# Two-layer transformer trunk with self-attention, cross-attention and gated feed-forward

A Trainium2 kernel in Tile, and a series of changes to it. Each change is traced through the code, then its result is given.

The kernel runs 256 tokens of width 1024 through two layers, each a `mixer` (self-attention), a `cross` block over a memory and an `ffn`, and ends with a row-wise normalisation. Weight blocks are loaded from HBM into `raw`, and ScalarE and VectorE split them into F32R parts `hi` and `lo`; three matmuls per 128-row slice of the contraction (hi·hi, hi·lo, lo·hi) accumulate in PSUM. The eight PSUM banks are divided into three `acc`, four `sc` and one `po` slots, while the residual `h` stays in SBUF, in transposed form until the last `ffn`. TensorE instructions keep the order in which the code writes them under `manual_schedule`, and dependencies between engines are derived from the accesses to each tile. In layer 1 the last projection accumulates onto the residual, which `nc.scalar.copy` places in four PSUM banks.

## The inputs

The reference program's inputs, by name, type and shape:

~~~text
x: float32 [1, 256, 1024]
mem: float32 [1, 256, 1024]
positions: int32 [1, 256]
norm_mix_g: float32 [2, 1024]
norm_xa_g: float32 [2, 1024]
norm_mem_g: float32 [2, 1024]
norm_ffn_g: float32 [2, 1024]
ab_w_in: float32 [1, 1024, 3072]
ab_w_out: float32 [1, 1024, 1024]
fox_w_in: float32 [1, 1024, 3088]
fox_b_f: float32 [1, 16]
fox_w_out: float32 [1, 1024, 1024]
xa_w_q: float32 [2, 1024, 256]
xa_w_kv: float32 [2, 1024, 512]
xa_w_out: float32 [2, 256, 1024]
ffn_w_up: float32 [2, 1024, 5632]
ffn_conv_w: float32 [2, 3, 5632]
ffn_conv_b: float32 [2, 5632]
ffn_w_down: float32 [2, 2816, 1024]
final_norm_g: float32 [1024]
~~~

## The kernel

This version passes the check below.

~~~python
from contextlib import ExitStack
import numpy as np
import concourse.bass as bass
import concourse.tile as tile
from concourse import mybir
from concourse._compat import with_exitstack
F32 = mybir.dt.float32
F32R = mybir.dt.float32r
BF16 = mybir.dt.bfloat16
I32 = mybir.dt.int32
AF = mybir.ActivationFunctionType
ALU = mybir.AluOpType
AX = mybir.AxisListType
P = 128
T = 256
D = 1024
KD = D // P
DH = 64
DFF = 2816
KF = DFF // P
BLK = 1024
WARM = 9
RAW = 4
LATER = -200
VISITS = ((2, 5, 8, 10, 13, 16, 18, 21, 23, 24), (6, 9, 11, 14, 16, 19, 21, 24, 26, 27))
EPS = 1e-6
SCALE = DH ** -0.5
MASKED = -1e30
G_MIX, G_XA, G_MEM, G_FFN = 0, 16, 32, 48
C_CONV = 64
C_BF = C_CONV + 2 * 4 * 2 * KF
C_FREQ = C_BF + 1
C_SIGN = C_FREQ + DH // 2
N_SMALL = C_SIGN + 1
PAD_SMALL = (2048 - 128 - 32) // 4
K_ID, K_ONE, K_TRI, K_NONE, K_MASK = 0, 128, 256, 384, 512
N_CONST = 512 + 128 + 384
DOWN = ((0, 8), (8, 15), (15, 22))
TWO_PI = 6.283185307179586
MAGIC = 12582912.0
def _pieces():
    rest, out = TWO_PI, []
    for bits in (8, 8, 8, 24):
        e = int(np.floor(np.log2(rest)))
        q = 2.0 ** (e - bits + 1)
        c = float(np.floor(rest / q) * q)
        out.append(c)
        rest -= c
    return out
class Block:
    def __init__(self, hi, lo):
        self.hi = hi
        self.lo = lo
@with_exitstack
def trunk(ctx: ExitStack, tc: tile.TileContext, a: dict, out: bass.AP):
    nc = tc.nc
    pool = lambda name, bufs=1, **kw: ctx.enter_context(tc.tile_pool(name=name, bufs=bufs, **kw))
    cst = pool("cst")
    def shift(n):
        pool(f"shift{len(shifts)}").tile([P, n // 4], F32, name=f"shift{len(shifts)}")
        shifts.append(n)
    shifts = []
    wraw = pool("wraw", 7)
    act = pool("act", 1)
    parts = pool("parts", 1)
    qkv = pool("qkv", 1)
    xin = pool("xin", 1)
    shift(64)
    wsp = pool("wsp", 5)
    tmp = pool("tmp", 2)
    tiny = pool("tiny", 2)
    far = pool("far", 1, space=bass.MemoryType.DRAM)
    psA = pool("psA", 3, space=bass.MemoryType.PSUM)
    psS = pool("psS", 4, space=bass.MemoryType.PSUM)
    psO = pool("psO", 1, space=bass.MemoryType.PSUM)
    NX, NG, NP, NB = 8, 16, 12, 10
    def bank(pl, tag, width=512):
        return pl.tile([P, 512], F32, tag=tag, name=tag)[:, :width]
    def accA():
        return bank(psA, "acc", T)
    def accS():
        return bank(psS, "sc", T)
    def order(later, earlier):
        tc.add_manual_dep(later.ins, earlier.ins.name,
                          mybir.DependencyInfo(mybir.DependencyClass.NoSync, mybir.DependencyReason.DATA),
                          reason="order")
    fences = []
    def fence(skip, on_act, on_dve):
        fences.append([skip, on_act, on_dve])
    def block(src, cols=BLK, pieces=2):
        raw = wraw.tile([P, BLK], F32, tag="raw", name="raw")
        hi = wsp.tile([P, BLK], F32R, tag="whi", name="whi")
        lo = wsp.tile([P, BLK], F32R, tag="wlo", name="wlo")
        nc.sync.dma_start(raw[:, :cols], src)
        step = cols // pieces
        for c in range(0, cols, step):
            s = slice(c, c + step)
            i = nc.scalar.activation(hi[:, s], raw[:, s], AF.Copy)
            j = nc.vector.tensor_sub(lo[:, s], raw[:, s], hi[:, s].bitcast(F32))
            for skip, on_act, on_dve in fences:
                if -4 < skip <= 0:
                    if on_act:
                        order(i, on_act)
                    order(j, on_dve)
        for f in fences:
            f[0] -= 1
        return Block(hi, lo)
    hall = act.tile([P, KD * T], F32, tag="h0", name="h0")
    h = [hall[:, k * T:(k + 1) * T] for k in range(KD)]
    small = cst.tile([P, PAD_SMALL], F32, name="small")
    half = cst.tile([P, 2], F32, name="half")
    const = cst.tile([P, N_CONST], F32, name="const")
    first = [wraw.tile([P, BLK], F32, tag="raw", name="raw") for _ in range(KD // 2)]
    nc.scalar.dma_start(small[:, :C_CONV], a["small"][:, :C_CONV])
    nc.scalar.preload_act_table_set("natural_log_exp_and_others")
    for k in range(KD):
        if k < 4:
            nc.sync.dma_start(h[k], a["x"][:, k * T:(k + 1) * T])
        elif k % 2 == 0:
            nc.sync.dma_start(hall[:, k * T:(k + 2) * T], a["x"][:, k * T:(k + 2) * T])
        nc.sync.dma_start(first[k // 2][:, (k % 2) * 4 * P:(k % 2 + 1) * 4 * P], a["ab_first"][k])
    ident = const[:, K_ID:K_ID + P]
    signs = cst.tile([P, 2 * P], F32R, name="signs")
    tri, negones = signs[:, :P], signs[:, P:]
    ones = const[:, K_ONE:K_ONE + P]
    nc.gpsimd.memset(half, -0.5)
    cmask = const[:, K_MASK + P:K_MASK + P + 384]
    masks = cst.tile([P, 4 * P], BF16, name="masks")
    identb, strict, causal = (masks[:, i * P:(i + 1) * P] for i in range(3))
    def late_constants():
        nc.sync.dma_start(const[:, T:], a["const"][:, T:])
        nc.sync.dma_start(small[:, C_CONV:N_SMALL], a["small"][:, C_CONV:])
        nc.vector.tensor_copy(signs, const[:, K_TRI:K_TRI + 2 * P])
        nc.vector.tensor_copy(identb, ident)
        nc.vector.tensor_copy(masks[:, P:3 * P], const[:, K_MASK:K_MASK + 2 * P])
    def col(c):
        return small[:, c:c + 1]
    def split_ps(ps, hi, lo):
        nc.scalar.activation(hi, ps, AF.Copy)
        nc.vector.tensor_sub(lo, ps, hi.bitcast(F32))
    def split_scaled(src, g, hi, lo):
        return (nc.scalar.activation(hi, src, AF.Copy, scale=g),
                nc.vector.scalar_tensor_tensor(lo, src, g, hi.bitcast(F32), op0=ALU.mult, op1=ALU.subtract))
    def act_pair(tag, bufs):
        return (xin.tile([P, T], F32R, tag=tag + "h", name=tag + "h", bufs=bufs),
                xin.tile([P, T], F32R, tag=tag + "l", name=tag + "l", bufs=bufs))
    class Normed:
        def __init__(self, src, g0, tag, bufs, skip=None):
            self.src, self.g0, self.tag, self.bufs, self.skip = src, g0, tag, bufs, skip
            self.res = []
        def step(self):
            k = len(self.res)
            self.res.append(act_pair(self.tag, self.bufs))
            i = split_scaled(self.src[k], col(self.g0 + k), *self.res[k])
            if k == KD - 1 and self.skip is not None:
                fence(self.skip, *i)
    def first_split():
        bs, res = [], []
        for k in range(KD):
            s = slice((k % 2) * 4 * P, (k % 2 + 1) * 4 * P)
            if k % 2 == 0:
                bs.append(Block(wsp.tile([P, BLK], F32R, tag="whi", name="whi"),
                                wsp.tile([P, BLK], F32R, tag="wlo", name="wlo")))
            b, raw = bs[-1], first[k // 2]
            res.append(act_pair("x", NX))
            nc.scalar.activation(b.hi[:, s], raw[:, s], AF.Copy)
            split_scaled(h[k], col(G_MIX + k), *res[k])
            nc.vector.tensor_sub(b.lo[:, s], raw[:, s], b.hi[:, s].bitcast(F32))
        return bs, res
    def warm_up():
        w = tmp.tile([P, 512], BF16, tag="rt", name="warm", bufs=2)
        nc.vector.memset(w, 0.0)
        ps = bank(psA, "acc")
        for _ in range(WARM):
            nc.tensor.matmul(ps, w[:, :P], w, start=True, stop=True)
    def turns(ps, n):
        for i in range(n):
            c = slice(i % 2 * P, (i % 2 + 1) * P)
            nc.tensor.transpose(ps[:, c], ident, ident)
    def pace():
        turns(bank(psO, "po", T), 6)
    class Stats:
        def __init__(self, keep="", one=False):
            self.n, self.keep, self.one = 0, keep, one
            self.acc = self.row = self.col = self.ssq = self.ps = None
        def add(self, t):
            sq = tmp.tile([P, T], F32, tag="sq", name="sq", bufs=3)
            nc.scalar.activation(sq, t, AF.Square)
            self.n += 1
            if self.n == KD and not self.one:
                self.parts = [self.acc, sq]
            else:
                if self.acc is not None:
                    nc.gpsimd.tensor_tensor(sq, sq, self.acc, op=ALU.add)
                self.acc = sq
                self.parts = [sq]
        def rows(self, src):
            both = tiny.tile([P, 4], F32, tag="ssq", name="ssq")
            for t in range(2):
                raw = wraw.tile([P, BLK], F32, tag="raw", name="raw")
                nc.sync.dma_start(raw, src[t])
                for i in range(2):
                    x = raw[:, i * D // 2:(i + 1) * D // 2]
                    s = both[:, 2 * i + t:2 * i + t + 1]
                    if i:
                        nc.vector.tensor_tensor_reduce(x, x, x, 1.0, 0.0, op0=ALU.mult, op1=ALU.add, accum_out=s)
                    else:
                        nc.scalar.activation(x, x, AF.Square, accum_out=s)
            self.ssq = both[:, 0:2]
            nc.vector.tensor_add(self.ssq, self.ssq, both[:, 2:4])
        def sums(self):
            if self.ssq is None:
                ps = self.ps = bank(psA, "acc")
                for t in range(2):
                    for i, p in enumerate(self.parts):
                        nc.tensor.matmul(ps[:, 2 * t:2 * t + 1], p[:, t * P:(t + 1) * P], ones[:, 0:1], start=i == 0,
                                         stop=i == len(self.parts) - 1)
            ms = tiny.tile([P, 2], F32, tag="ms", name="ms")
            nc.vector.tensor_scalar(ms, ps[:, 0:4:2] if self.ssq is None else self.ssq, 1.0 / D, EPS, op0=ALU.mult,
                                    op1=ALU.add)
            bufs = 1 if self.keep else 2
            self.col = tiny.tile([P, 2], F32, tag="rcol" + self.keep, name="rcol", bufs=bufs)
            nc.gpsimd.tensor_tensor(self.col, ms, half, op=ALU.pow)
        def spread(self, ps=None, idle=0):
            ps = ps or self.ps
            turns(ps[:, T:], idle)
            for t in range(2):
                nc.tensor.transpose(ps[:, t * P:(t + 1) * P], self.col[:, t:t + 1].broadcast_to([P, P]), ident)
            bufs = 1 if self.keep else 2
            self.row = act.tile([P, T], F32, tag="rrow" + self.keep, name="rrow", bufs=bufs)
            nc.scalar.copy(self.row, ps[:, :T])
    def proj(b, off, xs, ps, first=True, last=True, m=P, hooks={}, skip=False):
        n = 0
        for k, (xh, xl) in enumerate(xs):
            s = slice(off + k * m, off + k * m + m)
            end = last and k == len(xs) - 1
            for w, x in ((b.hi, xh), (b.hi, xl), (b.lo, xh)):
                nc.tensor.matmul(ps[:m], w[:, s], x, start=first and n == 0, stop=skip or end and w is b.lo,
                                 skip_group_check=skip)
                n += 1
                if n in hooks:
                    hooks[n]()
        return ps
    fw = cst.tile([P, KD, 32], F32, name="fw")
    def gate_weights():
        nc.sync.dma_start(fw, a["fox_f"])
        g = small[:, G_MIX + KD:G_MIX + 2 * KD]
        order(nc.vector.tensor_tensor(fw, fw, g.unsqueeze(2).broadcast_to([P, KD, 32]), op=ALU.mult), evacuated[0])
    def gates(ps):
        for k in range(KD):
            j = 32 * (k % 4)
            nc.tensor.matmul(ps[j:j + 32], fw[:, k], h[k], start=k < 4, stop=k > 3, skip_group_check=True)
        return ps
    def proj_nat(bs, xs, t, ps, hooks={}):
        s = slice(t * P, (t + 1) * P)
        n = 0
        for k, (xh, xl) in enumerate(xs):
            b = bs[k // 4]
            w = slice((k % 4) * T, (k % 4 + 1) * T)
            for x, y in ((xh, b.hi), (xh, b.lo), (xl, b.hi)):
                nc.tensor.matmul(ps, x[:, s], y[:, w], start=n == 0, stop=n == 3 * KD - 1)
                n += 1
                if n in hooks:
                    hooks[n]()
        return ps
    evacuated = []
    def evac_row(ps, st, name, scaled, skip=None):
        x = parts.tile([P, T], F32, tag="part", name=name, bufs=NP)
        if scaled:
            i = nc.vector.scalar_tensor_tensor(x, ps, SCALE, st.row, op0=ALU.mult, op1=ALU.mult)
        else:
            i = nc.vector.tensor_mul(x, ps, st.row)
        evacuated[:] = [i]
        if skip is not None:
            fence(skip, None, i)
        return x
    def evac_col(ps, st, t, tag, bufs):
        x = qkv.tile([P, T], F32, tag=tag, name=tag, bufs=bufs)
        nc.scalar.activation(x, ps, AF.Copy, scale=st.col[:, t:t + 1])
        return x
    def part():
        return parts.tile([P, T], F32R, tag="part", name="part", bufs=NP)
    HALF = (slice(0, DH), slice(DH, P))
    ADD = dict(start=False, stop=True, skip_group_check=True)
    class Stick:
        def __init__(self, i, q, k):
            self.q, self.k = q[HALF[i]], k[HALF[i]]
        def products(self):
            z = self.z = bank(psS, "sc", 384)
            q, k = self.q, self.k
            nc.tensor.matmul(z[:, 0:T], k[:, 0:P], q, start=True, stop=True, skip_group_check=True)
            yield
            nc.tensor.matmul(z[:, T:384], k[:, P:T], q[:, P:T], **ADD)
            yield
            for c in (0, T):
                nc.tensor.matmul(z[:, c:c + P], identb, strict, **ADD)
        def scores(self):
            z = self.z
            e = tmp.tile([P, 384], F32, tag="s1", name="s1", bufs=2)
            nc.scalar.activation(e, z, AF.Abs)
            nc.scalar.activation(e, e, AF.Exp, scale=-1.0)
            nc.scalar.activation(e, e, AF.Ln, bias=1.0)
            nc.vector.scalar_tensor_tensor(e, z, 0.0, e, op0=ALU.max, op1=ALU.add)
            self.sp = [tmp.tile([P, 384], F32R, tag="s2", name="s2", bufs=4) for _ in range(2)]
            self.last = nc.scalar.activation(self.sp[0], e, AF.Copy)
            nc.vector.tensor_sub(self.sp[1], e, self.sp[0].bitcast(F32))
        def weigh(self):
            z = self.z
            for sp in self.sp:
                nc.tensor.matmul(z[:, 0:T], tri, sp[:, 0:T], **ADD)
                nc.tensor.matmul(z[:, T:384], tri, sp[:, T:384], **ADD)
            for sp in self.sp:
                nc.tensor.matmul(z[:, P:T], negones, sp[:, T:384], **ADD)
            self.pt = tmp.tile([P, 384], F32, tag="pt", name="pt", bufs=3)
            nc.scalar.activation(self.pt, z, AF.Exp)
    class Soft:
        def __init__(self, i, q, k, decay=None):
            self.q, self.k, self.decay = q[HALF[i]], k[HALF[i]], decay
        CUT = ((slice(P, 384), slice(P, T), T), (slice(0, P), slice(0, P), P))
        def products(self):
            s = self.s = bank(psS, "sc", 384)
            q, k = self.q, self.k
            for i, (c, qs, n) in enumerate(self.CUT):
                nc.tensor.matmul(s[:, c], q[:, qs], k[:, 0:n], start=i == 0, stop=True, skip_group_check=True)
                yield
            if self.decay is not None:
                for c in (0, T):
                    nc.tensor.matmul(s[:, c:c + P], identb, causal, **ADD)
        def scores(self):
            s, cut = self.s, self.CUT
            mx = tiny.tile([P, 2], F32, tag="mx", name="mx", bufs=3)
            sm = tiny.tile([P, 2], F32, tag="sm", name="sm", bufs=3)
            p = self.p = tmp.tile([P, 384], F32, tag="s2", name="s2", bufs=4)
            for i, (c, _, n) in enumerate(cut):
                if self.decay is None:
                    other, op = cmask[:, c], ALU.add
                else:
                    other, op = self.decay[:, 0:n], ALU.subtract
                nc.vector.tensor_tensor_reduce(p[:, c], s[:, c], other, 1.0, -3.0e38, op0=op, op1=ALU.max,
                                               accum_out=mx[:, i:i + 1])
            nc.vector.tensor_scalar(mx, mx, -1.0, None, op0=ALU.mult)
            for i, (c, _, _) in enumerate(cut):
                nc.scalar.activation(p[:, c], p[:, c], AF.Exp, bias=mx[:, i:i + 1], accum_out=sm[:, i:i + 1])
            nc.vector.reciprocal(sm, sm)
            for i, (c, _, _) in enumerate(cut):
                nc.vector.tensor_scalar(p[:, c], p[:, c], sm[:, i:i + 1], None, op0=ALU.mult)
        def weigh(self):
            for c in (0, P, T):
                nc.tensor.transpose(self.s[:, c:c + P], self.p[:, c:c + P], ident)
            self.pt = tmp.tile([P, 384], F32, tag="pt", name="pt", bufs=3)
            nc.scalar.copy(self.pt, self.s)
    def both_products(heads):
        steps = [hd.products() for hd in heads]
        while steps:
            steps = [i for i in steps if next(i, i) is not i]
    def heads_out(heads, v, vc):
        po = bank(psO, "po", T)
        for m, (q, c) in enumerate(((slice(0, T), slice(0, T)), (slice(P, T), slice(T, 384)))):
            for i, hd in enumerate(heads):
                nc.tensor.matmul(po[i * DH:(i + 1) * DH, q], v[m][:, vc + i * DH:vc + (i + 1) * DH], hd.pt[:, c],
                                 start=m == 0, stop=m == 1)
        pr = act_pair("g", NG)
        split_ps(po, *pr)
        return pr
    sin = cst.tile([P, T], F32, name="sin")
    cos = cst.tile([P, T], F32, name="cos")
    def rope_angles():
        f = lambda n, dt=F32: xin.tile([P, T], dt, tag="gh", name=n, bufs=NG)[:, :DH]
        pi, ang, kk, kh = f("ri", I32)[:, :2], f("ra"), f("rk"), f("rh")
        pf = kk[:, :2]
        nc.sync.dma_start(pi, a["positions"])
        eng = nc.vector
        yield
        eng.tensor_copy(pf, pi)
        for t in range(2):
            eng.tensor_scalar(ang[:, t * DH // 2:(t + 1) * DH // 2], small[:, C_FREQ:C_SIGN], pf[:, t:t + 1], None,
                              op0=ALU.mult)
        for parts in (True, False):
            yield
            eng.tensor_scalar(kk, ang, 1.0 / TWO_PI, MAGIC, op0=ALU.mult, op1=ALU.add)
            eng.tensor_scalar(kk, kk, -MAGIC, None, op0=ALU.add)
            if parts:
                eng.tensor_scalar(kh, kk, MAGIC * 2048.0, -MAGIC * 2048.0, op0=ALU.add, op1=ALU.add)
                eng.tensor_tensor(kk, kk, kh, op=ALU.subtract)
            for c in _pieces():
                yield
                for n in (kh, kk) if parts else (kk,):
                    eng.scalar_tensor_tensor(ang, n, -c, ang, op0=ALU.mult, op1=ALU.add)
        yield
        pi_f = float(np.nextafter(np.float32(np.pi), np.float32(0)))
        eng.tensor_scalar(ang, ang, pi_f, -pi_f, op0=ALU.min, op1=ALU.max)
        angles.append(ang)
    angles = []
    def rope_sines(prev):
        s = tmp.tile([P, 2, 2, 4, DH // 2], F32, tag="wide", name="rs", bufs=5)
        for i, scale in enumerate((1.0, 0.5)):
            for t in range(2):
                x = angles[0][:, t * DH // 2:(t + 1) * DH // 2]
                prev, last = nc.scalar.activation(s[:, i, t], x.unsqueeze(1).broadcast_to([P, 4, DH // 2]), AF.Sin,
                                                  scale=scale), prev
                order(prev, last)
        order(nc.scalar.preload_act_table_set("natural_log_exp_and_others"), prev)
        angles.append(s)
    def rope_tables():
        ps = bank(psA, "acc")
        for i in range(4):
            nc.tensor.transpose(ps[:, i * P:(i + 1) * P], angles[1][:, i // 2, i % 2].rearrange("p a f -> p (a f)"),
                                ident)
        nc.scalar.activation(sin, ps[:, :T], AF.Copy, scale=small[:, C_SIGN:C_SIGN + 1])
        nc.scalar.activation(cos, ps[:, T:], AF.Square)
        nc.vector.tensor_scalar(cos, cos, -2.0, 1.0, op0=ALU.mult, op1=ALU.add)
    def swap(x):
        r = parts.tile([P, T], F32, tag="part", name="turned", bufs=NP)
        for i in range(4):
            nc.sync.dma_start(r[i * 32:i * 32 + 32], x[(i ^ 1) * 32:(i ^ 1) * 32 + 32])
        return r
    def rope(x, r):
        nc.gpsimd.tensor_tensor(x, x, cos, op=ALU.mult)
        order(nc.vector.tensor_mul(r, r, sin), evacuated[0])
        nc.vector.tensor_add(x, x, r)
    def decay_rows(ps, st):
        f = lambda n: xin.tile([P, T], F32, tag="gh", name=n, bufs=NG)[:16]
        x, e, u, w, one, c = (f(f"f{n}") for n in "xeuw1c")
        nc.gpsimd.memset(one, 1.0)
        nc.scalar.copy(x, ps[:16])
        for j in (32, 64, 96):
            nc.vector.tensor_add(x, ps[j:j + 16], x)
        nc.vector.tensor_mul(x, x, st.row[:16])
        nc.vector.tensor_scalar(x, x, small[:16, C_BF:C_BF + 1], None, op0=ALU.add)
        i = nc.scalar.activation(e, x, AF.Abs)
        ahead = nc.scalar.preload_act_table_set("natural_log_exp_and_others")
        order(ahead, i)
        order(nc.scalar.activation(e, e, AF.Exp, scale=-1.0), ahead)
        nc.vector.tensor_scalar(u, e, 1.0, None, op0=ALU.add)
        nc.scalar.activation(w, u, AF.Ln)
        nc.vector.scalar_tensor_tensor(u, u, -1.0, e, op0=ALU.add, op1=ALU.subtract)
        nc.vector.tensor_sub(w, w, u)
        nc.vector.scalar_tensor_tensor(x, x, 0.0, w, op0=ALU.min, op1=ALU.subtract)
        nc.vector.tensor_tensor_scan(c, one, x, 0.0, op0=ALU.mult, op1=ALU.add)
        kept = far.tile([16, T], F32, name="decay")
        nc.sync.dma_start(kept, c)
        def rows(hd):
            r = qkv.tile([P, T], F32, tag="bc", name="bc", bufs=NB)
            nc.sync.dma_start(r, kept[hd].partition_broadcast(P))
            return r
        return rows
    def residual(j, ps, stats, nxt):
        nc.vector.tensor_add(h[j], ps, h[j])
        nxt.step()
        stats.add(h[j])
    class Pipe:
        def __init__(self):
            self.due = []
            self.now = 0
        def at(self, delay, fn):
            self.due.append((self.now + delay, fn))
        def tick(self):
            self.now += 1
            run = [d for d in self.due if d[0] <= self.now]
            self.due = [d for d in self.due if d[0] > self.now]
            for _, fn in run:
                fn()
    mem = Stats("m")
    blocks = cst.tile([P, KD * T], F32, name="mem")
    mem2 = [blocks[:, k * 2 * T:(k + 1) * 2 * T] for k in range(KD // 2)]
    memT = [blocks[:, k * T:(k + 1) * T] for k in range(KD)]
    def mixer(layer, st, xs):
        if layer == 0:
            b0, xs = first_split()
        w, w_out = (a["ab_in"], a["ab_out"]) if layer == 0 else (a["fox_in"], a["fox_out"])
        pipe = Pipe()
        outs = [None] * 8
        decay = None
        pairs, turned = [None] * 8, [None] * 8
        heads = [None] * 8
        def launch(pr, q, k, v):
            pairs[pr] = q, k, v, [decay and decay(2 * pr + i) for i in range(2)]
            if layer == 0 and pr > 3:
                for x, r, d in ((q, turned[pr][0], 1), (k, turned[pr][1], 2)):
                    pipe.at(d + (pr < 7), lambda x=x, r=r: rope(x, r))
        def visit(n):
            if n >= 2:
                outs[n - 2] = heads_out(heads[n - 2], pairs[n - 2][2], (n % 2) * P)
            if n < 8:
                q, k, _, rows = pairs[n]
                heads[n] = [Stick(i, q, k) if layer == 0 and n < 4 else Soft(i, q, k, rows[i]) for i in range(2)]
                both_products(heads[n])
            if layer == 0 and n == 5:
                mem.spread(accA())
            if 1 <= n < 9:
                for hd in heads[n - 1]:
                    hd.weigh()
            if layer == 0 and n == 2:
                rope_tables()
            if n < 8:
                for hd in heads[n]:
                    hd.scores()
            if layer == 0 and n == 4:
                mem.sums()
            if layer == 0 and n == 1:
                pipe.at(1, lambda: rope_sines(heads[1][1].last))
        for n, step in enumerate(VISITS[layer]):
            pipe.at(step, lambda n=n: visit(n))
        for g in range(4):
            def pair(i, hooks=({}, {})):
                wi = w[6 * g + 4 * i:6 * g + 4 * i + 2]
                q = early if layer == 0 and g == 1 and i == 0 else proj(block(wi[0]), 0, xs, accA(), hooks=hooks[0])
                if hooks[0]:
                    return q, lambda: proj(block(wi[1]), 0, xs, accA(), hooks=hooks[1])
                q = evac_row(q, st, "q", True)
                turn = layer == 0 and g > 1
                if turn:
                    turned[2 * g + i] = [swap(q)]
                pipe.tick()
                k = evac_row(proj(b[3] if layer == 0 and g == 1 and i == 0 else block(wi[1]), 0, xs, accA()), st, "k", False)
                if turn:
                    turned[2 * g + i].append(swap(k))
                pipe.tick()
                return q, k
            if g == 0 and layer == 0:
                accs = [accS() for _ in range(4)]
                for n, (xh, xl) in enumerate(xs):
                    b, o = b0[n // 2], (n % 2) * 4 * P
                    for wt, x in ((b.hi, xh), (b.hi, xl), (b.lo, xh)):
                        for i, ps in enumerate(accs):
                            start = n == 0 and wt is b.hi and x is xh
                            nc.tensor.matmul(ps, wt[:, o + i * P:o + (i + 1) * P], x, start=start,
                                             stop=n == KD - 1 and wt is b.lo)
                b = [block(w[i], pieces=1) for i in (2, 3, 6)]
                nc.sync.dma_start(const[:, :T], a["const"][:, :T])
                st.rows(a["xt"])
                b.append(block(w[7]))
                st.sums()
                pv = [proj_nat(b, xs, t, accA()) for t in range(2)]
                early = proj(b[2], 0, xs, accA(), hooks={9: lambda: st.spread(bank(psO, "po"))})
                late_constants()
                v = [evac_col(ps, st, t, "v", 6) for t, ps in enumerate(pv)]
                for i in range(2):
                    q, k = (evac_row(accs[2 * i + j], st, "qk"[j], j == 0) for j in range(2))
                    launch(i, q, k, v)
                steps = rope_angles()
                next(steps)
                for i in range(12):
                    pipe.at(1 + i // 3, lambda: next(steps, None))
                continue
            elif g == 0:
                f = bank(psO, "po", T)
                def rates():
                    gates(f)
                    st.sums()
                q, more = pair(0, ({20: rates}, {15: lambda: st.spread(idle=2)}))
                k = more()
                q, k = evac_row(q, st, "q", True), evac_row(k, st, "k", False)
                decay = decay_rows(f, st)
            else:
                q, k = pair(0)
            if layer == 0 and g == 2:
                mem.rows(a["memt"])
                for i in range(KD // 2):
                    nc.sync.dma_start(mem2[i], a["mem"][:, i * 2 * T:(i + 1) * 2 * T])
            if g == 2:
                ms = Normed(memT, G_MEM + 8 * layer, "g", NG)
                for i in range(KD):
                    pipe.at(3 + i, ms.step)
            v = []
            launch(2 * g, q, k, v)
            b = [block(w[6 * g + 2]), block(w[6 * g + 3])]
            for t in range(2):
                v.append(evac_col(proj_nat(b, xs, t, (accA if g else accS)()), st, t, "v", 6))
                pipe.tick()
            q, k = pair(1)
            launch(2 * g + 1, q, k, v)
        ms = ms.res
        assert len(ms) == KD
        ks = mem_keys(layer, ms, pipe)
        nst, nxt = Stats(one=True), Normed(h, G_XA + 8 * layer, "x", NX, 2)
        open_ = []
        j = 0
        while j < 4:
            b = block(w_out[j])
            n = min(7, sum(o is not None for o in outs))
            open_.append((j, b, n, proj(b, 0, outs[:n], (accA, accA, accS, accS)[j](), last=False)))
            j += 1
            pipe.tick()
        assert not pipe.due
        for i, b, n, ps in open_:
            if n < 7:
                proj(b, n * P, outs[n:7], ps, first=False, last=False)
        for i, b, n, ps in open_:
            proj(b, 7 * P, outs[7:], ps, first=False)
            residual(i, ps, nst, nxt)
        for i in range(j, KD):
            residual(i, proj(block(w_out[i]), 0, outs, (accA, accA, accS, accS)[i % 4]()), nst, nxt)
        return nst, nxt.res, ms, ks
    def mem_keys(layer, ms, pipe):
        ks = []
        for i in range(2):
            ks.append(evac_row(proj(block(a["xa_k"][layer, i]), 0, ms, accA()), mem, "mk", False))
            pipe.tick()
        return ks
    class Cross:
        def __init__(self, i, q, k):
            self.q, self.k = q[HALF[i]], k[HALF[i]]
        def products(self):
            s = self.s = bank(psS, "sc")
            for t in range(2):
                nc.tensor.matmul(s[:, t * T:(t + 1) * T], self.q[:, t * P:(t + 1) * P], self.k, start=t == 0,
                                 stop=True, skip_group_check=True)
                yield
        def scores(self):
            s = self.s
            mx = tiny.tile([P, 2], F32, tag="mx", name="mx", bufs=3)
            sm = tiny.tile([P, 2], F32, tag="sm", name="sm", bufs=3)
            nc.vector.tensor_reduce(mx, s.rearrange("p (t m) -> p t m", t=2), AX.X, ALU.max, negate=True)
            p = self.p = tmp.tile([P, 512], F32, tag="wide", name="xp", bufs=5)
            cut = [slice(t * T, (t + 1) * T) for t in range(2)]
            for t, c in enumerate(cut):
                nc.scalar.activation(p[:, c], s[:, c], AF.Exp, bias=mx[:, t:t + 1], accum_out=sm[:, t:t + 1])
            nc.vector.reciprocal(sm, sm)
            for t, c in enumerate(cut):
                nc.vector.tensor_scalar(p[:, c], p[:, c], sm[:, t:t + 1], None, op0=ALU.mult)
        def weigh(self, copy):
            for t in range(2):
                for m in range(2):
                    nc.tensor.transpose(self.s[:, m * T + t * P:m * T + (t + 1) * P],
                                        self.p[:, t * T + m * P:t * T + (m + 1) * P], ident)
            self.pt = tmp.tile([P, 512], F32, tag="wide", name="xpt", bufs=5)
            return copy(self.pt, self.s)
    def cross(layer, st, xs, ms, ks):
        hd = []
        bq = [block(a["xa_q"][layer, i]) for i in range(2)]
        acc = [proj(bq[i], 0, xs[:7], accS(), last=False, hooks={9: st.sums} if i else {}) for i in range(2)]
        for i in range(2):
            proj(bq[i], 7 * P, xs[7:], acc[i], first=False)
        st.spread()
        for i in range(2):
            q = evac_row(acc[i], st, "mq", True, None if i else 2)
            hd += [Cross(j, q, ks[i]) for j in range(2)]
        def scores():
            both_products(hd[:2])
            both_products(hd[2:])
            for x in hd:
                x.scores()
        b = [block(a["xa_v"][layer, i]) for i in range(2)]
        v = [evac_col(proj_nat(b, ms, 0, bank(psO, "po", T), hooks={13: scores}), mem, 0, "mv", 2)]
        v.append(evac_col(proj_nat(b, ms, 1, accA()), mem, 1, "mv", 2))
        copied = [x.weigh(nc.vector.tensor_copy if i % 2 else nc.scalar.copy) for i, x in enumerate(hd)]
        fence(2, *copied[2:])
        def outp(pr):
            po = accA() if pr else bank(psO, "po", T)
            for m in range(2):
                for i in range(2):
                    c = slice((2 * pr + i) * DH, (2 * pr + i + 1) * DH)
                    nc.tensor.matmul(po[i * DH:(i + 1) * DH], v[m][:, c], hd[2 * pr + i].pt[:, m * T:(m + 1) * T],
                                     start=m == 0, stop=m == 1)
            r = act_pair("g", NG)
            split_ps(po, *r)
            return r
        outs = [outp(0), outp(1)]
        nst, nxt = Stats(one=True), Normed(h, G_FFN + 8 * layer, "x", NX, 2)
        b = [block(a["xa_o"][layer, i]) for i in range(2)]
        def part(j, ps, k, steps=(0, 1, 2)):
            s = slice(((j % 4) * 2 + k) * P, ((j % 4) * 2 + k + 1) * P)
            w, (xh, xl) = b[j // 4], outs[k]
            for n in steps:
                nc.tensor.matmul(ps, (w.hi, w.lo, w.hi)[n][:, s], (xh, xh, xl)[n], start=k == 0 and n == 0,
                                 stop=k == 1 and n == 2)
            return ps
        acc = [part(j, (accA, accA, accS, accS)[j](), 0, (0, 1)) for j in range(4)]
        for j in range(4):
            part(j, acc[j], 0, (2,))
        for j in range(KD):
            if j >= 4:
                acc.append(part(j, (accA, accA, accS, accS)[j % 4](), 0))
            residual(j, part(j, acc[j], 1), nst, nxt)
        return nst, nxt.res
    def ffn(layer, st, xs):
        if layer == 0:
            gate_weights()
        gs = []
        base = C_CONV + layer * 4 * 2 * KF
        def renorm():
            tags = [(t, n) for t, n in (("bc", NB), ("v", 6)) for _ in range(n)]
            for k in range(KD):
                t = tmp.tile([P, T], F32, tag="sq", name="hr", bufs=3)
                nc.gpsimd.tensor_tensor(t, h[k], st.row, op=ALU.mult)
                hi, lo = (qkv.tile([P, T], F32R, tag=t_, name="xn", bufs=n) for t_, n in tags[2 * k:2 * k + 2])
                split_scaled(t, col(G_FFN + 8 * layer + k), hi, lo)
                xn.append((hi, lo))
        xn = []
        def turn_blocks(k):
            nc.vector.transpose(blocks[:, k * T:(k + 1) * T], h[k])
        def move_blocks():
            for i in range(4):
                for j in range(4):
                    src = blocks[i * 32:i * 32 + 32].rearrange("p (k t j f) -> p t k j f", k=KD, t=2, j=4)[:, :, :, j]
                    dst = hall[j * 32:j * 32 + 32].rearrange("p (t k i f) -> p t k i f", t=2, k=KD, i=4)[:, :, :, i]
                    for t in range(2):
                        nc.sync.dma_start(dst[:, t], src[:, t])
        def glu(f, u, c, pss):
            for i in range(2):
                j = base + (i * KF + f) * 4
                o = i * T
                x = pss[i]
                if f < RAW:
                    x = u[:, o:o + T]
                    nc.vector.tensor_mul(x, pss[i], st.row)
                nc.scalar.activation(c[:, o:o + T], x, AF.Identity, scale=col(j + 2), bias=col(j + 3))
                for d in (1, 2):
                    nc.vector.scalar_tensor_tensor(c[:, o + d:o + T], x[:, 0:T - d], col(j + 2 - d),
                                                   c[:, o + d:o + T], op0=ALU.mult, op1=ALU.add)
            gate, val = c[:, 0:T], c[:, T:2 * T]
            nc.scalar.activation(gate, gate, AF.Silu)
            nc.vector.tensor_mul(gate, gate, val)
            pr = (part(), part()) if f < NP // 2 else act_pair("g", NG)
            split_ps(gate, *pr)
            gs.append(pr)
        n, full = 0, []
        first = [accA(), accS()]
        fb = [block(a["up"][layer, i], pieces=1) for i in range(2)]
        for k in range(KD):
            for i in range(2):
                proj(fb[i], k * P, xs[k:k + 1], first[i], first=k == 0, last=k == KD - 1)
        for f in range(KF):
            u = tmp.tile([P, 2 * T], F32, tag="wide", name="u", bufs=5) if f < RAW else None
            c = tmp.tile([P, 2 * T], F32, tag="wide", name="c", bufs=5)
            pss = []
            for i in range(2):
                if f == 0:
                    pss.append(first[i])
                    continue
                hooks = ({6: st.sums}, {11: lambda: st.spread(idle=4), 21: pace})[i] if f == 1 else {}
                w = block(a["up"][layer, 2 * f + i], pieces=1)
                pair = layer == 1 and KF - 6 <= f < KF - 2
                if pair:
                    if i == 0:
                        full.append(bank(*((psO, "po"), (psA, "acc"), (psS, "sc"), (psS, "sc"))[f - KF + 6]))
                    acc = full[-1][:, i * T:(i + 1) * T]
                else:
                    acc = (accS, accA)[i if full else n % 7 % 2]()
                    n += 1
                pss.append(proj(w, 0, xs if f < RAW else xn, acc, first=not (pair and i), hooks=hooks,
                                skip=pair))
            if f == 0:
                held = u, c, pss
                continue
            for args in ([(0,) + held] if f == 1 else []) + [(f, u, c, pss)]:
                with tc.high_priority(offset=LATER if f < 6 else 0):
                    glu(*args)
            if f == 1:
                renorm()
            if layer == 1 and 8 <= f < 8 + KD:
                turn_blocks(f - 8)
            if layer == 1 and f == 11 + KD:
                move_blocks()
        if layer == 1:
            return down_rows(gs, [full[:2], full[2:]])
        nst, nxt = Stats(one=True), Normed(h, G_MIX + 8, "x", NX, 3)
        for j in range(KD):
            ps = accA()
            for i, (k0, k1) in enumerate(DOWN):
                b = block(a["down"][j, :, k0 * P:k1 * P], (k1 - k0) * P, pieces=1)
                proj(b, 0, gs[k0:k1], ps, first=i == 0, last=k1 == KF)
            residual(j, ps, nst, nxt)
        return nst, nxt.res
    def down_rows(gs, acc):
        gain = mem2[:2]
        for c in range(2):
            nc.sync.dma_start(gain[c], a["final"][c].partition_broadcast(P))
        for t in range(2):
            for c in range(2):
                nc.scalar.copy(acc[t][c], hall[:, t * D + c * 512:t * D + (c + 1) * 512])
        def step(b, k, t, cs=(0, 1)):
            s = slice(t * P, (t + 1) * P)
            gh, gl = gs[k]
            for x, y in ((gh, b.hi), (gh, b.lo), (gl, b.hi)):
                for c in cs:
                    nc.tensor.matmul(acc[t][c], x[:, s], y[:, c * 512:(c + 1) * 512], start=False,
                                     stop=k == KF - 1 and x is gl, skip_group_check=True)
        def wide(name):
            return tmp.tile([P, 512], F32, tag="wide", name=name, bufs=5)
        def finish(t):
            both = tiny.tile([P, 4], F32, tag="ssq", name="ssq")
            ms, col = both[:, 2:3], both[:, 3:4]
            for c in range(2):
                nc.scalar.activation(wide("sq"), acc[t][c], AF.Square, accum_out=both[:, c:c + 1])
            o = [wide("out") for _ in range(2)]
            nc.vector.tensor_scalar(ms, both[:, 0:1], 1.0 / D, EPS, op0=ALU.mult, op1=ALU.add)
            if t:
                nc.vector.tensor_mul(o[0], acc[t][0], gain[0])
            nc.vector.scalar_tensor_tensor(ms, both[:, 1:2], 1.0 / D, ms, op0=ALU.mult, op1=ALU.add)
            nc.gpsimd.tensor_tensor(col, ms, half[:, 0:1], op=ALU.pow)
            for c in range(2):
                if t and c == 0:
                    nc.scalar.activation(o[c], o[c], AF.Copy, scale=col)
                else:
                    nc.vector.scalar_tensor_tensor(o[c], acc[t][c], col, gain[c], op0=ALU.mult, op1=ALU.mult)
                (nc.scalar if t and c == 0 else nc.sync).dma_start(out[t * P:(t + 1) * P, c * 512:(c + 1) * 512], o[c])
        last = KF - 4
        bs = [block(a["down_rows"][k], pieces=1) for k in range(2)]
        for t in range(2):
            for k in range(2):
                step(bs[k], k, t)
        for k in range(2, last):
            b = block(a["down_rows"][k], pieces=1)
            for t in range(2):
                step(b, k, t)
        bs = []
        for k in range(last, KF):
            bs.append(block(a["down_rows"][k], pieces=1))
            step(bs[-1], k, 0)
        finish(0)
        for c in range(2):
            for k in range(last, KF):
                step(bs[k - last], k, 1, (c,))
        finish(1)
    with tc.manual_schedule(engines={mybir.EngineType.PE}):
        warm_up()
        st, xs = Stats(), None
        for layer in range(2):
            st, xs, ms, ks = mixer(layer, st, xs)
            st, xs = cross(layer, st, xs, ms, ks)
            st, xs = ffn(layer, st, xs) or (None, None)
def _layout(inp):
    c = np.ascontiguousarray
    def kt(w):
        return w.reshape(w.shape[0] // P, P, w.shape[1]).transpose(1, 0, 2)
    def tiles(w, js):
        k = kt(w)
        return np.concatenate([k[:, :, j * P:(j + 1) * P].reshape(P, -1) for j in js], axis=1)
    def qkv(w):
        k = kt(w)
        out = []
        for g in range(4):
            out += [tiles(w, [j]) for j in (2 * g, KD + 2 * g)]
            out += [k[:, i:i + 4, 2 * D + g * T:2 * D + (g + 1) * T].reshape(P, -1) for i in (0, 4)]
            out += [tiles(w, [j]) for j in (2 * g + 1, KD + 2 * g + 1)]
        return c(np.stack(out))
    d = {}
    d["x"] = c(kt(inp["x"][0].T).reshape(P, -1))
    d["mem"] = c(kt(inp["mem"][0].T).reshape(P, -1))
    d["xt"], d["memt"] = (c(inp[n][0].reshape(2, P, D)) for n in ("x", "mem"))
    d["positions"] = c(inp["positions"][0].reshape(2, P).T)
    d["ab_in"] = qkv(inp["ab_w_in"][0])
    k = kt(inp["ab_w_in"][0]).transpose(1, 0, 2)
    d["ab_first"] = c(np.concatenate([k[:, :, j * P:(j + 1) * P] for j in (0, KD, 1, KD + 1)], axis=2))
    fox = inp["fox_w_in"][0]
    d["fox_in"] = qkv(fox[:, :3 * D])
    f = np.zeros((P, KD, 32), np.float32)
    f[:, :, :16] = kt(fox[:, 3 * D:])
    d["fox_f"] = f
    for n, w in (("ab_out", inp["ab_w_out"][0]), ("fox_out", inp["fox_w_out"][0])):
        d[n] = c(np.stack([tiles(w, [j]) for j in range(KD)]))
    st = lambda f, ws: c(np.stack([np.stack(f(w)) for w in ws]))
    d["xa_q"] = st(lambda w: [tiles(w, [j]) for j in range(2)], inp["xa_w_q"])
    d["xa_k"] = st(lambda w: [tiles(w, [j]) for j in range(2)], inp["xa_w_kv"])
    d["xa_v"] = st(lambda w: [kt(w[:, T:])[:, i:i + 4].reshape(P, -1) for i in (0, 4)], inp["xa_w_kv"])
    d["xa_o"] = st(lambda w: [tiles(w, range(i, i + 4)) for i in (0, 4)], inp["xa_w_out"])
    d["up"] = st(lambda w: [tiles(w, [i * KF + f]) for f in range(KF) for i in range(2)], inp["ffn_w_up"])
    d["down"] = c(np.stack([tiles(inp["ffn_w_down"][0], [j]) for j in range(KD)]))
    d["down_rows"] = c(inp["ffn_w_down"][1].reshape(KF, P, D))
    d["final"] = c(inp["final_norm_g"].reshape(2, D // 2))
    small = np.zeros((P, N_SMALL), np.float32)
    vec = lambda v: v.reshape(-1, P).T
    for base, n in ((G_MIX, "norm_mix_g"), (G_XA, "norm_xa_g"), (G_MEM, "norm_mem_g"), (G_FFN, "norm_ffn_g")):
        for l in range(2):
            small[:, base + 8 * l:base + 8 * l + 8] = vec(inp[n][l])
    for l in range(2):
        for i in range(4):
            v = inp["ffn_conv_w"][l, i] if i < 3 else inp["ffn_conv_b"][l]
            small[:, C_CONV + l * 8 * KF + i:C_CONV + (l + 1) * 8 * KF:4] = vec(v)
    small[:16, C_BF] = inp["fox_b_f"][0]
    freq = (10000.0 ** (-np.arange(DH // 2) / (DH // 2))).astype(np.float32)
    small[:, C_FREQ:C_SIGN] = freq
    small[:, C_SIGN] = np.where(np.arange(P) % DH < DH // 2, -1.0, 1.0)
    d["small"] = small
    const = np.zeros((P, N_CONST), np.float32)
    i = np.arange(P)
    const[:, K_ID:K_ID + P] = np.eye(P)
    const[:, K_TRI:K_TRI + P] = np.where(i[:, None] >= i[None, :], -1.0, 0.0)
    const[:, K_NONE:K_NONE + P] = -1.0
    const[:, K_ONE:K_ONE + P] = 1.0
    const[:, K_MASK:K_MASK + P] = np.where(i[:, None] >= i[None, :], MASKED, 0.0)
    for j in (P, P + T):
        const[:, K_MASK + j:K_MASK + j + P] = np.where(i[:, None] >= i[None, :], 0.0, MASKED)
    d["const"] = const
    return d
def kernel(**inputs):
    import concourse.bacc as bacc
    from concourse.bass_utils import run_bass_kernel_spmd
    inp = {k: np.asarray(v) for k, v in inputs.items()}
    arrays = _layout(inp)
    nc = bacc.Bacc("TRN2", target_bir_lowering=False, num_devices=1)
    aps = {n: nc.dram_tensor(n, v.shape, mybir.dt.from_np(v.dtype), kind="ExternalInput").ap()
           for n, v in arrays.items()}
    out = nc.dram_tensor("out", (T, D), F32, kind="ExternalOutput").ap()
    with tile.TileContext(nc) as tc:
        trunk(tc, aps, out)
    r = run_bass_kernel_spmd(nc, [arrays], core_ids=[0])
    return r.results[0]["out"].reshape(1, T, D)
~~~

## The check

Each version is built for the chip and then run in the instruction-level simulator with its race detector on. The run must end, and the outputs must be finite and agree with the reference within bounds. A version can fail by a data race (a PSUM bank conflict among them), a semaphore race, a deadlock, NaN or inf, wrong values, a read of memory that it has not written, or a refusal by the build. The simulator fills memory that was never written with NaN and refuses most reads of bytes that still belong to an earlier tile. Tile gives a tile its slot at its first write; tiles of one tag take their slots in the order in which the code first writes them, while other ready work may be reordered; a deadlock over slots is found when the kernel is built.

## Change 1, to the kernel above

~~~diff
--- before.py
+++ after.py
@@ -65,7 +65,7 @@
     parts = pool("parts", 1)
     qkv = pool("qkv", 1)
     xin = pool("xin", 1)
-    shift(64)
+    shift(256)
     wsp = pool("wsp", 5)
     tmp = pool("tmp", 2)
     tiny = pool("tiny", 2)
@@ -80,6 +80,10 @@
         return bank(psA, "acc", T)
     def accS():
         return bank(psS, "sc", T)
+    def weave(x):
+        return x.rearrange("p (h j c) -> p j h c", h=2, c=4)
+    def product(ps, w, x, **kw):
+        nc.tensor.matmul(weave(ps), w, weave(x), **kw)
     def order(later, earlier):
         tc.add_manual_dep(later.ins, earlier.ins.name,
                           mybir.DependencyInfo(mybir.DependencyClass.NoSync, mybir.DependencyReason.DATA),
@@ -235,8 +239,8 @@
             s = slice(off + k * m, off + k * m + m)
             end = last and k == len(xs) - 1
             for w, x in ((b.hi, xh), (b.hi, xl), (b.lo, xh)):
-                nc.tensor.matmul(ps[:m], w[:, s], x, start=first and n == 0, stop=skip or end and w is b.lo,
-                                 skip_group_check=skip)
+                product(ps[:m], w[:, s], x, start=first and n == 0, stop=skip or end and w is b.lo,
+                        skip_group_check=skip)
                 n += 1
                 if n in hooks:
                     hooks[n]()
@@ -663,8 +667,8 @@
             s = slice(((j % 4) * 2 + k) * P, ((j % 4) * 2 + k + 1) * P)
             w, (xh, xl) = b[j // 4], outs[k]
             for n in steps:
-                nc.tensor.matmul(ps, (w.hi, w.lo, w.hi)[n][:, s], (xh, xh, xl)[n], start=k == 0 and n == 0,
-                                 stop=k == 1 and n == 2)
+                product(ps, (w.hi, w.lo, w.hi)[n][:, s], (xh, xh, xl)[n], start=k == 0 and n == 0,
+                        stop=k == 1 and n == 2)
             return ps
         acc = [part(j, (accA, accA, accS, accS)[j](), 0, (0, 1)) for j in range(4)]
         for j in range(4):
@@ -775,8 +779,8 @@
             gh, gl = gs[k]
             for x, y in ((gh, b.hi), (gh, b.lo), (gl, b.hi)):
                 for c in cs:
-                    nc.tensor.matmul(acc[t][c], x[:, s], y[:, c * 512:(c + 1) * 512], start=False,
-                                     stop=k == KF - 1 and x is gl, skip_group_check=True)
+                    product(acc[t][c], x[:, s], y[:, c * 512:(c + 1) * 512], start=False,
+                            stop=k == KF - 1 and x is gl, skip_group_check=True)
         def wide(name):
             return tmp.tile([P, 512], F32, tag="wide", name=name, bufs=5)
         def finish(t):
~~~

The change issues the matmuls of `proj`, `part` and `step` through interleaved views made by `weave`, and enlarges the `shift` tile to 256 bytes. Two things are to be checked: whether `weave(ps)` and `weave(x)` cover every column in one same order at widths 256 and 512, and whether all SBUF pools still fit and stay validly placed after `shift(256)`.

`weave` splits the free axis as `(h j c)` with `h=2, c=4` and walks it as `j h c`. At width 256 position (j, h, c) is column 128h + 4j + c with j from 0 to 31; at 512 it is 256h + 4j + c with j to 63. Both maps name every column once. `proj` and `part` pair a 256-column `ps` with [P, T] operands, and `step` pairs a 512-column `acc[t][c]` with 512 columns of `y`. Output and moving view have the same shape, so each product lands in its own column, the woven halves of a `full` bank still write all 512 columns before `step` adds to them, and three free dimensions remain per view.

`shift(256)` makes a [P, 64] F32 tile that no line writes or reads. The other pools need 19,328 (`cst`), 28,672, 11,264, 12,288, 18,432, 49,152, 40,960 (`wsp`), 29,184 (`tmp`) and 416 bytes per partition, so the total is 209,952. The Trainium skill, page "SBUF — State Buffer", gives about 208 KiB usable, 212,992 bytes, and asks for element-aligned starts. The 192-byte move of `wsp`, `tmp` and `tiny` is a multiple of 32, so both demands are met.

Verdict: it passes the check.

Result: the version passed the check.

## Change 2, on top of change 1

~~~diff
--- before.py
+++ after.py
@@ -262,7 +262,7 @@
             b = bs[k // 4]
             w = slice((k % 4) * T, (k % 4 + 1) * T)
             for x, y in ((xh, b.hi), (xh, b.lo), (xl, b.hi)):
-                nc.tensor.matmul(ps, x[:, s], y[:, w], start=n == 0, stop=n == 3 * KD - 1)
+                product(ps, x[:, s], y[:, w], start=n == 0, stop=n == 3 * KD - 1)
                 n += 1
                 if n in hooks:
                     hooks[n]()
@@ -528,8 +528,8 @@
                     for wt, x in ((b.hi, xh), (b.hi, xl), (b.lo, xh)):
                         for i, ps in enumerate(accs):
                             start = n == 0 and wt is b.hi and x is xh
-                            nc.tensor.matmul(ps, wt[:, o + i * P:o + (i + 1) * P], x, start=start,
-                                             stop=n == KD - 1 and wt is b.lo)
+                            product(ps, wt[:, o + i * P:o + (i + 1) * P], x, start=start,
+                                    stop=n == KD - 1 and wt is b.lo)
                 b = [block(w[i], pieces=1) for i in (2, 3, 6)]
                 nc.sync.dma_start(const[:, :T], a["const"][:, :T])
                 st.rows(a["xt"])
@@ -667,8 +667,8 @@
             s = slice(((j % 4) * 2 + k) * P, ((j % 4) * 2 + k + 1) * P)
             w, (xh, xl) = b[j // 4], outs[k]
             for n in steps:
-                product(ps, (w.hi, w.lo, w.hi)[n][:, s], (xh, xh, xl)[n], start=k == 0 and n == 0,
-                        stop=k == 1 and n == 2)
+                nc.tensor.matmul(ps, (w.hi, w.lo, w.hi)[n][:, s], (xh, xh, xl)[n], start=k == 0 and n == 0,
+                                 stop=k == 1 and n == 2)
             return ps
         acc = [part(j, (accA, accA, accS, accS)[j](), 0, (0, 1)) for j in range(4)]
         for j in range(4):
@@ -779,8 +779,8 @@
             gh, gl = gs[k]
             for x, y in ((gh, b.hi), (gh, b.lo), (gl, b.hi)):
                 for c in cs:
-                    product(acc[t][c], x[:, s], y[:, c * 512:(c + 1) * 512], start=False,
-                            stop=k == KF - 1 and x is gl, skip_group_check=True)
+                    nc.tensor.matmul(acc[t][c], x[:, s], y[:, c * 512:(c + 1) * 512], start=False,
+                                     stop=k == KF - 1 and x is gl, skip_group_check=True)
         def wide(name):
             return tmp.tile([P, 512], F32, tag="wide", name=name, bufs=5)
         def finish(t):
~~~

The change moves `proj_nat` and the first mixer group to `product`, and returns `part` and `step` to plain matmuls. Two things are to be checked: whether `weave` pairs each output column with its own moving column in `proj_nat` and `accs`, and whether the woven `proj` writes mark every column of the `full` banks, so that plain `step` matmuls add to the seeded `acc`.

In `proj_nat` the moving slice `y[:, w]` has T = 256 columns, and every caller passes a 256-column `ps`. In the first group, `x` is [P, T] and each of the four `accs` is an `accS()` of 256 columns. `weave` maps position (j, h, c) to column 128h + 4j + c on both sides, 32 × 2 × 4 = 256 distinct columns. Column n therefore meets column n, and the plain reads in `evac_col` and `evac_row` find it in place. Each bank still has one start and 23 additions.

For layer 1 and f = 16 to 19, `proj` with i = 0 starts on columns 0–255 of a `full` bank, and i = 1 writes 256–511 with no start. The Trainium skill, page "PSUM — Partial Sum Buffer", states that a start clears the whole bank's bits, that a strided output sets them only on columns it addresses, and that ScalarE writes leave them alone. The two woven halves address all 512 columns on 128 partitions. No later start enters these held banks, so plain `step` matmuls with `start=False` add to the copied `hall`.

Verdict: it passes the check.

Result: the version passed the check.

## Change 3, on top of change 1

~~~diff
--- before.py
+++ after.py
@@ -65,7 +65,7 @@
     parts = pool("parts", 1)
     qkv = pool("qkv", 1)
     xin = pool("xin", 1)
-    shift(256)
+    shift(64)
     wsp = pool("wsp", 5)
     tmp = pool("tmp", 2)
     tiny = pool("tiny", 2)
@@ -262,7 +262,7 @@
             b = bs[k // 4]
             w = slice((k % 4) * T, (k % 4 + 1) * T)
             for x, y in ((xh, b.hi), (xh, b.lo), (xl, b.hi)):
-                nc.tensor.matmul(ps, x[:, s], y[:, w], start=n == 0, stop=n == 3 * KD - 1)
+                product(ps, x[:, s], y[:, w], start=n == 0, stop=n == 3 * KD - 1)
                 n += 1
                 if n in hooks:
                     hooks[n]()
@@ -528,8 +528,8 @@
                     for wt, x in ((b.hi, xh), (b.hi, xl), (b.lo, xh)):
                         for i, ps in enumerate(accs):
                             start = n == 0 and wt is b.hi and x is xh
-                            nc.tensor.matmul(ps, wt[:, o + i * P:o + (i + 1) * P], x, start=start,
-                                             stop=n == KD - 1 and wt is b.lo)
+                            product(ps, wt[:, o + i * P:o + (i + 1) * P], x, start=start,
+                                    stop=n == KD - 1 and wt is b.lo)
                 b = [block(w[i], pieces=1) for i in (2, 3, 6)]
                 nc.sync.dma_start(const[:, :T], a["const"][:, :T])
                 st.rows(a["xt"])
~~~

The change returns the `shift` tile to 64 bytes and also routes the matmuls of `proj_nat` and the first mixer group through `product`. Two things are to be checked: whether `weave` gives output and moving operand equal shape and column order in every caller of `product`, and whether woven `proj` writes mark all columns of the `full` banks onto which `step` accumulates with `start=False`.

`product` now has five callers. `proj`, `proj_nat`, `part` and the `accs` loop pass outputs of T = 256 columns with moving operands of 256: [P, T] tiles, or the slice `y[:, w]`. Both views become [128, 32, 2, 4] over columns 128h + 4j + c. `step` passes 512 and 512, giving [128, 64, 2, 4] over 256h + 4j + c. Each map is a permutation shared by both sides, so results stay at their own columns for the plain readers. `shift(64)` is the size in the printed kernel and takes 192 bytes less, so the pools fit.

A `full` bank receives 24 matmuls from `proj` on columns 0–255, the first with a start, then 24 on 256–511 without one. By the page "PSUM — Partial Sum Buffer" of the Trainium skill, the start clears the bank's bits and a strided output marks the columns it addresses. The first write to each upper column overwrites, and afterwards all 512 are marked. `nc.scalar.copy` changes data only. `step` reaches those columns in another walk, but marks belong to columns, so every addition finds its mark.

Verdict: it passes the check.

Result: the version passed the check.
